# A change to a kernel

A Trainium2 kernel in raw Bass. Each change is traced through the code before it is run; then its result is given, and at the end why.

## The inputs

From the reference program:

~~~python
D_MODEL = 1024
BATCH = 1
SEQ = 512
DEPTH = 2
CHUNK = 64
Q_BLOCK = 128
EPS = 1e-6
SSD_HEAD_DIM = 64
SSD_WIDTH = D_MODEL // 2
SSD_HEADS = SSD_WIDTH // SSD_HEAD_DIM
SSD_GROUPS = 2
SSD_STATE = 64
CONV_WIDTH = 4
XBC_WIDTH = SSD_WIDTH + 2 * SSD_GROUPS * SSD_STATE
POOL_WINDOWS = (2, 4, 8, 16)
POOL_GROUPS = len(POOL_WINDOWS)
POOL_WIDTH = D_MODEL // 4
POOL_GROUP_DIM = POOL_WIDTH // POOL_GROUPS
SB_HEAD_DIM = 64
SB_WIDTH = D_MODEL // 4
SB_HEADS = SB_WIDTH // SB_HEAD_DIM
MIX_WIDTH = SSD_WIDTH + POOL_WIDTH + SB_WIDTH
IN_WIDTH = SSD_WIDTH + XBC_WIDTH + SSD_HEADS + POOL_WIDTH + 3 * SB_WIDTH
PEER_HEADS = 8
PEER_TOPK = 16
N_KEYS = 128
N_EXPERTS = N_KEYS * N_KEYS
PEER_QDIM = 256
PEER_HALF = PEER_QDIM // 2
PEER_BLOCK = 128
kernel_name = "hybrid_ssd_pool_stickbreak_peer"
_drawn_inputs = setup_inputs
def setup_inputs(seed: int = 0):
    key = jax.random.key(seed)
    ks = jax.random.split(key, 22)
    L, D = DEPTH, D_MODEL
    f32 = jnp.float32
    nrm = jax.random.normal
    dt0 = jnp.exp(jax.random.uniform(ks[9], (L, SSD_HEADS), f32,
                                     float(np.log(1e-3)), float(np.log(1e-1))))
    return {
        'x': nrm(ks[0], (BATCH, SEQ, D), f32),
        'c': nrm(ks[1], (BATCH, D), f32),
        'ada_w': nrm(ks[2], (L, D, 6 * D), f32) * (0.5 * D ** -0.5),
        'ada_b': nrm(ks[3], (L, 6 * D), f32) * 0.01,
        'mix_norm_g': 1.0 + 0.05 * nrm(ks[4], (L, D), f32),
        'ffn_norm_g': 1.0 + 0.05 * nrm(ks[5], (L, D), f32),
        'w_in': nrm(ks[6], (L, D, IN_WIDTH), f32) * D ** -0.5,
        'conv_w': nrm(ks[7], (L, CONV_WIDTH, XBC_WIDTH), f32) * CONV_WIDTH ** -0.5,
        'conv_b': nrm(ks[8], (L, XBC_WIDTH), f32) * 0.01,
        'dt_bias': dt0 + jnp.log(-jnp.expm1(-dt0)),
        'a_log': jnp.log(jax.random.uniform(ks[10], (L, SSD_HEADS), f32, 1.0, 16.0)),
        'd_skip': 1.0 + 0.05 * nrm(ks[11], (L, SSD_HEADS), f32),
        'ssd_norm_g': 1.0 + 0.05 * nrm(ks[12], (L, SSD_WIDTH), f32),
        'pool_w': nrm(ks[13], (L, POOL_GROUPS, POOL_GROUP_DIM, POOL_GROUP_DIM), f32) * POOL_GROUP_DIM ** -0.5,
        'pool_scale': 1.0 + 0.1 * nrm(ks[14], (L, POOL_WIDTH), f32),
        'w_out': nrm(ks[15], (L, MIX_WIDTH, D), f32) * MIX_WIDTH ** -0.5,
        'peer_wq': nrm(ks[16], (L, D, PEER_HEADS * PEER_QDIM), f32) * D ** -0.5,
        'peer_keys': nrm(ks[17], (L, PEER_HEADS, 2, N_KEYS, PEER_HALF), f32) * PEER_HALF ** -0.5,
        'peer_u': nrm(ks[18], (L, N_EXPERTS, D), f32) * D ** -0.5,
        'peer_v': nrm(ks[19], (L, N_EXPERTS, D), f32),
        'final_norm_g': 1.0 + 0.05 * nrm(ks[20], (D,), f32),
    }
def setup_inputs(seed=0):
    import zlib
    import numpy as np
    out = dict(_drawn_inputs(seed))
    spreads = {}
    factors = {'conv_b': 3.489}
    for name, (base, spread) in spreads.items():
        noise = np.random.default_rng([zlib.crc32(name.encode()), seed]).standard_normal(out[name].shape)
        drawn = base * np.exp(spread * noise) if base else spread * noise
        out[name] = jnp.asarray(drawn.astype(out[name].dtype))
    for name, factor in factors.items():
        out[name] = (out[name] * factor).astype(out[name].dtype)
    return out
~~~

## The kernel

This version passes the check below. Parts that the changes do not touch are left out, as marked.

~~~python
from contextlib import ExitStack
import concourse.bass as bass
from concourse import mybir
F32 = mybir.dt.float32
F32R = mybir.dt.float32r
U32 = mybir.dt.uint32
ALU = mybir.AluOpType
ACT = mybir.ActivationFunctionType
AX = mybir.AxisListType
P = 128
LAYERS = 2
D = 1024
KT = D // P
T = 512
# ... lines 15 to 21 left out
N_IN = 18
# ... lines 23 to 26 left out
N_KEYS = 128
OUT0 = N_IN
# ... lines 29 to 31 left out
STREAM = EV0 + N_KEYS
# ... lines 33 to 42 left out
FIRST_ADA = (0, 2, 1, 4, 3, 6, 5, 7)
assert sorted(FIRST_ADA) == list(range(KT))
# ... lines 45 to 71 left out
    if not GATE0 <= n < GATE1:
        return []
    i = n - GATE0
    first = i // 2 * 3 + i % 2
    return [q for q in ([first] if i % 2 == 0 else [first, first + 1]) if q < QUADS]
assert [q for n in range(N_KEYS) for q in quads_of(n)] == list(range(QUADS))
STORES = 4
STORE_KEYS = N_KEYS // STORES
def stores_of(n):
    return [(c, part) for c in range(GSTORED) for part in range(STORES)
            if (c + 1) * CHUNK_QUADS - 1 in quads_of(n - part)]
assert sum(len(stores_of(n)) for n in range(N_KEYS)) == GSTORED * STORES
RING = 5
UG = HK + EXTRA
GATHERS = 2 * UG
U_GATHERS = [0] * N_KEYS
for _n in range(GATHER0, GATE0):
    U_GATHERS[_n] = 2 if _n < GATHER0 + 4 else 1
for _n in range(GATE0, GATE1):
    U_GATHERS[_n] = 2 if len(quads_of(_n + 1)) < 2 or _n % GATE_LOOP == 0 or _n % 16 == 12 else 1
for _n in range(GATE1, N_KEYS - 1):
# ... lines 93 to 99 stand in the diff
          ("w_dt", KT * HEADS), ("pool_w", 2 * P)]
PCOL = {}
_c = 0
for _n, _w in PARAMS:
    PCOL[_n] = (_c, _w)
# ... lines 105 to 110 stand in the diff
Y_BANK = (3, 4, 5, 2)
ATT_BANK = (((2, 0), (3, 0), (4, 0), (3, 384)), ((5, 0), (6, 0), (7, 0), (6, 384)))
ATT_FROM = (2, 5)
ATT_OUT = (2, 2)
RHS_PARTS = 2 * KT + 1
HI_PARTS = 2 * KT + 5
SCORES = 5
OUT_PARTS = 12
class Steps:
    def __init__(self, eng, sem, settled=None):
        self.eng, self.sem, self.settled, self.n = eng, sem, settled, 0
    def settle(self):
        self.eng.sem_inc(self.settled, 1)
    def mark(self, ins):
        ins.then_inc(self.sem, 1)
        self.n += 1
        return self.n
    def link(self, ins):
        ins.then_inc(self.sem, 1)
        self.n += 1
        self.eng.wait_ge(self.sem, self.n)
def build(nc, xT, cT, final_g, adaw, wst, params, keysT, u_0, u_1, v_0, v_1, g_dram, a_dram, outT):
    u_rows, v_rows = (u_0, u_1), (v_0, v_1)
    ctx = ExitStack()
    with ctx:
# ... lines 136 to 160 left out
        hH = sb("hH", [P, KT, T], F32R)
        hL = sb("hL", [P, KT, T], F32R)
        w_raw = sb("w_raw", [P, RAWS, D])
        w_hi = [sb(f"w_hi{s}", [P, KT, P], F32R) for s in range(2)]
        w_lo = [sb(f"w_lo{s}", [P, KT, P], F32R) for s in range(2)]
# ... lines 166 to 196 left out
        pj = sb("pj", [P, N_IN, PJW], where=mixer)
# ... lines 198 to 237 left out
        sb("r_pad", [P, N_IN * PJW], where=router)
# ... lines 239 to 295 left out
        banks = ctx.enter_context(nc.psum_tensor("banks", [P, 8, T], F32))
        bank = [banks[:, i, :] for i in range(8)]
# ... lines 298 to 316 left out
        s_tile = sem("tile_done")
        s_taken = sem("tile_taken")
# ... lines 319 to 429 left out
        def _(sp):
# ... lines 431 to 434 left out
            def load_w(l, n):
                g = l * STREAM + n
# ... lines 437 to 464 left out
            for l in range(LAYERS):
                for n in range(0 if l > 0 else RAWS, STREAM):
# ... lines 467 to 483 left out
                    if EV0 + 6 <= n < STREAM - 2 and (n - EV0 + 2) % GROUP == 0:
# ... lines 485 to 494 left out
        def _(pool):
# ... lines 496 to 528 left out
            def lo(l, n):
                g = l * STREAM + n
                pool.wait_ge(s_tile, g - 1)
                pool.wait_ge(s_wh, g + 1)
                pool.tensor_tensor(w_lo[g % 2][:, :, :].rearrange("p a b -> p (a b)"), w_raw[:, g % RAWS, :],
                                   w_hi[g % 2][:, :, :].rearrange("p a b -> p (a b)").bitcast(F32),
                                   ALU.subtract).then_inc(s_wl, 1)
# ... lines 536 to 546 left out
            for l in range(LAYERS):
# ... lines 548 to 551 left out
                for n in range(POOL_LO0, POOL_LO1):
                    if n == POOL_LO0:
                        pool.wait_ge(s_wl, l * STREAM + n)
                    lo(l, n)
# ... lines 556 to 564 left out
        def _(act):
            steps = Steps(act, s_act)
            def hi(l, n):
                g = l * STREAM + n
                if g == LAYERS * STREAM:
                    return
                act.wait_ge(s_raw[g % RAWS], (g // RAWS + 1) * 16)
                if g >= 2:
                    act.wait_ge(s_tile, g - 1)
                nc.scalar.activation(w_hi[g % 2][:, :, :].rearrange("p a b -> p (a b)"), w_raw[:, g % RAWS, :],
                                     ACT.Copy).then_inc(s_wh, 1)
# ... lines 576 to 580 left out
            def norm_root(m):
                act.wait_ge(s_ssum, m + 1)
                seed_root(bank[3][:, 0:P], slice(0, P), eps_x, s_root)
            def root_table():
                nc.scalar.preload_act_table_set("natural_log_exp_and_others")
            def normed_hi(l, which):
                for k in range(KT):
                    act.wait_ge(s_nrm, l * 2 * KT + (which * KT + k + 1))
                    nc.scalar.activation(hH[:, k, :], h32[:, k, :], ACT.Identity,
                                         bias=mod[:, 3 * which, k:k + 1]).then_inc(s_hh, 1)
            def ada_rows(at, i):
                n = at * ADA_SETS + i
                act.wait_ge(s_adat, n * KT + KT)
                if n >= 2:
                    act.wait_ge(s_adam, n - 1)
                nc.scalar.activation(row_place(n), bank[ADA_BANK[at][i]][:, :], ACT.Copy).then_inc(s_arow, 1)
            act.wait_ge(s_cin, 16)
            nc.scalar.activation(tiny[:, 0, 0:KT], cond[:, :], ACT.Silu).then_inc(s_cond, 1)
            for l in range(LAYERS):
                root_table()
                for k in range(KT):
                    if l > 0:
                        act.wait_ge(s_x, (l - 1) * KT + k + 1)
# ... lines 604 to 615 stand in the diff
                normed_hi(l, 0)
                def conv_silu(j):
                    act.wait_ge(s_conv, l * CONVS + j + 1)
                    nc.scalar.activation(xbc[:, j, :], xbc[:, j, :], ACT.Silu).then_inc(s_xbc, 1)
                def seg_exp(tt):
                    for g in range(2):
                        act.wait_ge(s_seg, l * 8 + tt * 2 + g + 1)
                        nc.scalar.activation(seg[:, g, :], seg[:, g, :], ACT.Exp).then_inc(s_exp, 1)
                def att_exps(h):
                    act.wait_ge(s_zv, l * SCORES + h + 2)
                    if h >= 2:
                        act.wait_ge(s_nlk, l * 4 + h - 1)
                    else:
                        act.wait_ge(s_y, l * NT + NT)
                    steps.link(nc.scalar.activation(ez[h % 2][:, :], zs[h][:, :], ACT.Abs))
                    nc.scalar.activation(ez[h % 2][:, :], ez[h % 2][:, :], ACT.Exp, scale=-1.0).then_inc(s_ez, 1)
                def att_logs(h):
                    act.wait_ge(s_ez, l * 4 + h + 1)
                    nc.scalar.activation(ez[h % 2][:, :], ez[h % 2][:, :], ACT.Ln, bias=ones[:, 0:1]).then_inc(s_lg, 1)
                def tile_copy(n):
                    scale = HD ** -0.5 if n in (Q0, Q0 + PAIR) else 1.0
                    nc.scalar.activation(pj[:, n, PAD:PJW], bank[n % 2][:, :], ACT.Copy, scale=scale).then_inc(s_taken, 1)
                for n in range(N_IN - 1):
# ... lines 639 to 645 left out
                    hi(l, n + 2)
                    tile_copy(n)
                    if 1 <= n <= CONVS:
                        conv_silu(n - 1)
                    if n == 2:
                        act.wait_ge(s_dtg, l + 1)
                        nc.scalar.activation(dt_part, bank[4][:, :], ACT.Copy).then_inc(s_dtp, 1)
                    if n == 3:
                        act.wait_ge(s_dt1, l + 1)
                        nc.scalar.activation(tiny[:, 3, :], tiny[:, 2, :], ACT.Exp)
                        nc.scalar.activation(tiny[:, 4, 0:HEADS], pcol("a_log"), ACT.Exp).then_inc(s_dt2, 1)
                        act.wait_ge(s_dt3, l + 1)
                        nc.scalar.activation(tiny[:, 6, :], tiny[:, 5, :], ACT.Ln).then_inc(s_dt4, 1)
                    if l == 0 and n == KT + 1:
                        ada_rows(0, 1)
                    if n == Z0 + 4:
                        act.wait_ge(s_taken, l * TAKEN + Z0 + 4 + 2)
                        nc.scalar.activation(pj[:, Z0:Z0 + 4, PAD:PJW], pj[:, Z0:Z0 + 4, PAD:PJW], ACT.Silu).then_inc(s_zsi, 1)
                att_exps(0)
                att_exps(1)
                nc.scalar.preload_act_table_set("natural_log")
                att_logs(0)
# ... lines 668 to 676 stand in the diff
                seed_root(bank[1][:, 0:2 * P], slice(P, 3 * P), eps_y, s_yroot)
                act.wait_ge(s_pmv, l + 1)
                nc.scalar.activation(hH[:, 4:6, :], mixed[:, 4:6, :], ACT.Copy).then_inc(s_hh, 1)
                act.wait_ge(s_vt, l + 1)
                for j in range(2):
                    ins = nc.scalar.activation(v_tok[:, :, j * P:(j + 1) * P],
                                               bank[5 + j][:, :].rearrange("p (t c) -> p t c", t=NT), ACT.Copy)
                ins.then_inc(s_vtv, 1)
                def att_weights(h):
                    act.wait_ge(s_arg, l * 4 + h + 1)
                    nc.scalar.activation(arg[h % 2][:, :], arg[h % 2][:, :], ACT.Exp).then_inc(s_w, 1)
                for g in range(2):
                    act.wait_ge(s_ymix, l * 2 + g + 1)
                    nc.scalar.activation(hH[:, 2 * g:2 * g + 2, :], mixed[:, 2 * g:2 * g + 2, :], ACT.Copy).then_inc(s_hh, 1)
                att_weights(0)
                att_weights(1)
                att_exps(2)
                hi(l, OUT0 + 2)
                att_exps(3)
                nc.scalar.preload_act_table_set("natural_log")
                att_logs(2)
                att_logs(3)
                root_table()
                act.wait_ge(s_ayv, l * 2 + 1)
                nc.scalar.activation(hH[:, 6, :], mixed[:, 6, :], ACT.Copy).then_inc(s_hh, 1)
                hi(l, OUT0 + 3)
                att_weights(2)
                hi(l, OUT0 + 4)
                att_weights(3)
                hi(l, OUT0 + 5)
                act.wait_ge(s_ayv, l * 2 + 2)
                nc.scalar.activation(hH[:, 7, :], mixed[:, 7, :], ACT.Copy).then_inc(s_hh, 1)
                hi(l, OUT0 + 6)
                hi(l, OUT0 + 7)
                act.wait_ge(s_rhs, l * RHS_PARTS + KT + 1)
                for k in range(KT - 1):
                    act.wait_ge(s_taken, l * TAKEN + OUT0 + k + 3)
                    norm_square(k)
                    if k == 3:
# ... lines 716 to 723 stand in the diff
                    hi(l, WQ0 + n + 2)
                    act.wait_ge(s_sc, l * N_Q + n + 1)
                    nc.scalar.activation(qT[:, s, :], bank[s][:, :], ACT.Copy).then_inc(s_taken, 1)
                    if n == N_Q - 1:
                        nc.scalar.preload_act_table_set("gelu_and_others")
                    if l == 0 and n in (5, 9):
                        ada_rows(1, (n - 5) // 4)
                if l == 0:
                    ada_rows(1, 2)
                for n in range(N_KEYS):
                    for q in quads_of(n):
                        act.wait_ge(s_oh, l * QUADS + q + 1)
                        for t in range(QUAD):
                            oh = oneh[q % OH_SLOTS][:, 1, t, :]
                            ins = nc.scalar.activation(oh, oh, ACT.Copy, scale=idxT[:, 2, q * QUAD + t:q * QUAD + t + 1])
                        ins.then_inc(s_gh, 1)
                    hi(l, U0 + n + 2)
                    p = n // 2
                    if n % 2 == 0 and l * GROUPS + p // 2 > 0:
                        act.wait_ge(s_ast[p % 2], (l * GROUPS + p // 2) * 16)
                    nc.scalar.activation(act_out[:, p % 2, n % 2, :], bank[n % 2][:, 0:TD], ACT.Gelu).then_inc(s_taken, 1)
# ... lines 745 to 783 left out
                for b in range(N_KEYS):
# ... lines 785 to 787 left out
                    if b < N_KEYS - 1:
                        hi(l, EV0 + b + 2)
            root_table()
            for k in range(KT):
                act.wait_ge(s_x, (LAYERS - 1) * KT + k + 1)
                norm_square(k)
            norm_root(2 * LAYERS)
        @block.tensor
        def _(pe):
            mm = nc.tensor.matmul
            steps = Steps(pe, None, s_pset)
            def project(l, n, s, tokens=None):
                t = slice(0, T) if tokens is None else tokens
                pe.wait_ge(s_wh, l * STREAM + n + 1)
                pe.wait_ge(s_wl, l * STREAM + n + 1)
                pe.wait_ge(s_taken, l * TAKEN + n + 1)
                for k in range(KT):
                    for a, b in ((w_hi, hH), (w_hi, hL), (w_lo, hH)):
                        last = mm(bank[s][:, 0:t.stop - t.start], a[s][:, k, :], b[:, k, t],
                                  start=(k == 0 and a is w_hi and b is hH),
                                  stop=(k == KT - 1 and a is w_lo))
                last.then_inc(s_tile, 1)
            def project_pair(l, n, rhs):
# ... lines 811 to 825 stand in the diff
                        pe.wait_ge(s_sq, m * KT + k + 1)
                    elif k == 0:
                        pe.wait_ge(s_sq, m * KT + 4)
                    for j in range(NT):
                        last = mm(bank[3][32 * j:32 * j + 32, 0:P], ones[:, 0:32], h32[:, k, j * P:(j + 1) * P],
                                  start=(k == 0), stop=(k == KT - 1))
                last.then_inc(s_ssum, 1)
            def root_rows(out, c):
                for j in range(NT):
                    last = mm(out[:, j * P:(j + 1) * P], ident[:, 32 * j:32 * j + 1].broadcast_to([P, P]),
                              nrm[:, 2, c:c + P], start=True, stop=True)
                return last
            def norm_rows(m):
                pe.wait_ge(s_nroot, m + 1)
                root_rows(bank[2], 0).then_inc(s_rows, 1)
            pe.sem_inc(s_taken, 2)
            pe.sem_inc(s_scv, 2)
            pe.sem_inc(s_sc, 2)
            pe.sem_inc(s_gv, 2)
            pe.wait_ge(s_cond, 1)
            for l in range(LAYERS):
                def ada_chunk(at, c):
                    n = at * ADA_CHUNKS + c
                    i, k = c // KT, c % KT
                    if at == 0 and i >= 1 and k == 0:
                        pe.wait_ge(s_arow, i)
                    first, final = 0, KT - 1
                    if n < KT:
                        first, final = FIRST_ADA[0], FIRST_ADA[-1]
                    pe.wait_ge(*ada_sem(n))
                    for j in range(ADA_GROUPS):
                        last = mm(bank[ADA_BANK[at][i]][32 * j:32 * j + 32, :],
                                  tiny[:, 0, k:k + 1].broadcast_to([P, 32]),
                                  ada_place(n)[:, j * T:(j + 1) * T], start=(k == first), stop=(k == final))
                    last.then_inc(s_adat, 1)
                def modulation(at, i, b):
                    n = at * ADA_SETS + i
                    pe.wait_ge(s_arow, n + 1)
                    out = bank[b][:, i * 2 * KT:(i + 1) * 2 * KT].rearrange("p (j m) -> p m j", m=T // P)
                    for m in range(T // P):
                        ins = mm(out[:, m, :], row_place(n)[:, m * P:(m + 1) * P], ident[:, 0:P:P // ADA_GROUPS], start=True, stop=True)
                    ins.then_inc(s_adam, 1)
                if l == 0:
                    for c in FIRST_ADA[0:3]:
                        ada_chunk(0, c)
                    pe.wait_ge(s_const, 11)
                norm_groups(2 * l)
# ... lines 873 to 882 stand in the diff
                    ada_chunk(0, KT)
                dta = tiny[:, 7, :].rearrange("p (t h) -> p t h", t=NT)
                def dt_groups():
                    pe.wait_ge(s_h32, l + 1)
                    w_dt = PCOL["w_dt"][0]
                    for k in range(KT):
                        last = mm(bank[4][32 * (k % 4):32 * (k % 4) + 32, :],
                                  par[:, w_dt + k * HEADS:w_dt + k * HEADS + 32], h32[:, k, :],
                                  start=(k < 4), stop=(k >= 4))
                    last.then_inc(s_dtg, 1)
                def dt_tokens():
                    pe.wait_ge(s_dtp, l + 1)
                    if l == 0:
                        pe.wait_ge(s_const, 16)
                    for tt in range(NT):
                        last = mm(bank[4][:, tt * HEADS:(tt + 1) * HEADS], dt_part[:, tt * P:(tt + 1) * P], dt_sum,
                                  start=True, stop=True)
                    last.then_inc(s_dtm, 1)
                def decay_sums():
                    pe.wait_ge(s_dta, l + 1)
                    mm(bank[5][:, 64:96], tri_le[:, :], tiny[:, 7, :], start=True, stop=True)
                    mm(bank[5][:, 96:128], ones[:, :], tiny[:, 7, :], start=True, stop=True).then_inc(s_acs, 1)
# ... lines 905 to 917 left out
                def c_by_b():
# ... lines 919 to 921 left out
                    for g in range(2):
                        r = slice(64 * g, 64 * g + 64)
                        for tt in range(NT):
                            t = slice(tt * P, (tt + 1) * P)
                            last = mm(bank[5 - 2 * g][:, t], xbc[r, 4, t], xbc[r, 5, t], start=True, stop=True)
                        last.then_inc(s_cb, 1)
                def decay_rows(tt):
                    for g in range(2):
# ... lines 930 to 933 left out
                        for h in range(4):
                            last = mm(bank[2 if g == 0 else 6][:, h * P:(h + 1) * P],
# ... lines 936 to 938 left out
                def scan_step(tt):
# ... lines 940 to 944 left out
                    for g in range(2):
                        pe.wait_ge(s_sm, l * 8 + tt * 2 + g + 1)
                        for h in range(4):
                            hh = 4 * g + h
                            last = mm(bank[3][:, hh * HD:(hh + 1) * HD], smat[:, g, h * P:(h + 1) * P],
                                      xdt[:, tt, hh * HD:(hh + 1) * HD], start=True, stop=True)
                    if tt >= 1:
                        pe.wait_ge(s_st, l * 3 + tt)
                        for g in range(2):
                            r = slice(64 * g, 64 * g + 64)
                            last = mm(bank[4 + g][:, g * 256:(g + 1) * 256], xbc[r, 5, tt * P:(tt + 1) * P],
                                      state[r, :], start=True, stop=True)
                    if tt < NT - 1:
                        pe.wait_ge(s_xdd, l * 3 + tt + 1)
                        for g in range(2):
                            r = slice(64 * g, 64 * g + 64)
                            last = mm(bank[5][r, 0:256], b_tok[:, tt, r], xdd[:, g * 256:(g + 1) * 256],
# ... lines 962 to 971 left out
                def pool_mixed():
# ... lines 973 to 975 left out
                    for j in range(2):
                        last = mm(bank[2 + 4 * j][:, :], pw[:, j, :], pooled[:, j, :], start=True, stop=True)
                    last.then_inc(s_pm, 1)
                def score(h, i, b, o):
                    r = slice(64 * (h % 2), 64 * (h % 2) + 64)
                    j = h // 2 * PAIR
                    return mm(bank[b][:, o:o + W4[i]], pj[r, K0 + j, PAD + i * P:PAD + (i + 1) * P],
                              pj[r, Q0 + j, PAD + i * P:PJW], start=True, stop=True)
                for n in range(2, N_IN):
                    project(l, n, n % 2)
                    if l == 0 and n != KT + 1:
                        ada_chunk(0, KT + n - 1 if n <= KT else KT + n - 2)
# ... lines 988 to 1028 left out
                def att_scores():
                    pe.wait_ge(s_taken, l * TAKEN + N_IN + 2)
# ... lines 1031 to 1037 left out
                def att_sums(h, rows=range(NT)):
# ... lines 1039 to 1042 left out
                    for i in rows:
                        b, o = ATT_BANK[h % 2][i]
                        for j in range(i, NT):
                            last = mm(bank[b][:, o + (j - i) * P:o + W4[i]],
# ... lines 1047 to 1050 left out
                def att_out(p):
# ... lines 1052 to 1055 left out
                    for i in range(NT):
                        for h in range(2):
                            last = mm(bank[ATT_OUT[p]][64 * h:64 * h + 64, i * P:T],
# ... lines 1059 to 1062 left out
                def out_blocks(o, first, ks, t0):
                    for k in range(len(ks)):
                        b = o * len(ks) + k
                        t, c = OUT0 + t0 + b // KT, b % KT
                        if c == 0 or k == 0:
                            pe.wait_ge(s_wh, l * STREAM + t + 1)
                            pe.wait_ge(s_wl, l * STREAM + t + 1)
                        for a, r in ((w_hi, hH), (w_hi, hL), (w_lo, hH)):
                            last = mm(bank[o % 2][:, :], a[t % 2][:, c, :], r[:, ks[k], :],
                                      start=(k == 0 and a is w_hi and r is hH),
                                      stop=(k == len(ks) - 1 and a is w_lo))
                        if c == KT - 1:
                            last.then_inc(s_tile, 1)
# ... lines 1076 to 1096 left out
                pe.wait_ge(s_taken, l * TAKEN + N_IN + 2)
                for g in range(2):
                    for k in range(2):
                        for j in range(NT):
                            last = mm(bank[1][32 * j:32 * j + 32, g * P:(g + 1) * P], ones[:, 0:32],
# ... lines 1102 to 1134 left out
                if l == 0:
                    for c in range(2):
                        ada_chunk(1, c)
                norm_rows(2 * l + 1)
                if l == 0:
                    for c in range(2, GAP_ADA):
                        ada_chunk(1, c)
                pe.wait_ge(s_keys, (l + 1) * 16)
                def scores(n, s):
                    pe.wait_ge(s_taken, l * TAKEN + n + (WQ0 + 3))
                    pe.wait_ge(s_scv, l * N_Q + n + 1)
                    for tt in range(NT):
                        last = mm(bank[2 + s][:, tt * P:(tt + 1) * P], qT[:, s, tt * P:(tt + 1) * P],
# ... lines 1148 to 1150 left out
                for n in range(N_Q - 1):
# ... lines 1152 to 1154 left out
                    if l == 0:
                        for c in chunks_of(n):
                            ada_chunk(1, c)
# ... lines 1158 to 1172 left out
                def extra_rows():
                    pe.wait_ge(s_rt, l * (NT - 1) + 1)
                    mm(bank[3][:, 0:3 * HK], spread[0:32, :],
# ... lines 1176 to 1204 left out
                def gate_tiles(i, tiles):
                    for j in range(tiles):
                        u_tile(i * GATE_LOOP + (GATE0 + j), j % 2)
                        for u in quads_of(GATE0 + j):
# ... lines 1209 to 1211 left out
                            for t in range(QUAD):
                                last = mm(bank[2 + u % 2][:, t * P:(t + 1) * P], oneh[u % OH_SLOTS][:, 0, t, :],
# ... lines 1214 to 1218 left out
                for n in range(GATE0 + loops * GATE_LOOP, GATE1):
                    u_tile(n, n % 2)
                    for u in quads_of(n):
# ... lines 1222 to 1224 left out
                        for t in range(QUAD):
                            last = mm(bank[2 + u % 2][:, t * P:(t + 1) * P], oneh[u % OH_SLOTS][:, 0, t, :],
# ... lines 1227 to 1231 left out
                def v_block(b, j, first=False, final=False):
                    pe.wait_ge(s_wh, l * STREAM + b + (EV0 + 1))
                    pe.wait_ge(s_wl, l * STREAM + b + (EV0 + 1))
                    pe.wait_ge(s_coef, l * N_KEYS + b + 1)
                    for k in (2, 3, 4, 5, 6, 7, 0, 1) if first else range(KT):
                        if first and k < 2:
                            pe.wait_ge(s_taken, l * TAKEN + TAKEN + 1 + k)
                        for w, c in ((w_hi, c_hi), (w_hi, c_lo), (w_lo, c_hi)):
                            last = mm(bank[k][:, TG:T], w[j % 2][:, k, :], c[:, j, :],
                                      start=(first and w is w_hi and c is c_hi), stop=(final and w is w_lo))
                        if final:
                            if k == 0:
                                pe.wait_ge(s_gd, (l + 1) * GATHERS)
                            nc.tensor.transpose(bank[k][:, 0:P], vacc[:, k * P:(k + 1) * P], ident[:, :])
                            last = mm(bank[k][:, P:TG], vacc2[:, k * P:(k + 1) * P], token_of[:, :], start=True, stop=True)
                            if k < KT - 1:
                                last.then_inc(s_out, 1)
                    last.then_inc(s_tile, 1)
                pe.wait_ge(s_gv, l * QUADS + QUADS + 2)
                if l == 0:
                    pe.wait_ge(s_modr, 1)
                for j in range(GROUP):
                    v_block(j, j, first=(j == 0))
                with pe.Fori(1, GROUPS - 1) as g:
                    for j in range(GROUP):
                        v_block(g * GROUP + j, j)
                for j in range(GROUP):
                    v_block(N_KEYS - GROUP + j, j, final=(j == GROUP - 1))
            norm_groups(2 * LAYERS)
            norm_rows(2 * LAYERS)
        @block.vector
        def _(dve):
            steps = Steps(dve, s_dve, s_dset)
            link = steps.link
# ... lines 1266 to 1272 stand in the diff
                dve.wait_ge(s_wh, g + 1)
                v.tensor_tensor(w_lo[g % 2][:, :, :].rearrange("p a b -> p (a b)"), w_raw[:, g % RAWS, :],
                                w_hi[g % 2][:, :, :].rearrange("p a b -> p (a b)").bitcast(F32),
                                ALU.subtract).then_inc(s_wl, 1)
            def inv_root(psum, count, c):
                link(v.scalar_tensor_tensor(nrm[:, 3, c], nrm[:, 2, c], -0.5, nrm[:, 2, c], ALU.mult, ALU.mult))
                link(v.scalar_tensor_tensor(nrm[:, 3, c], psum, count * EPS, nrm[:, 3, c], ALU.add, ALU.mult))
                return v.scalar_tensor_tensor(nrm[:, 2, c], nrm[:, 3, c], 1.5, nrm[:, 2, c], ALU.add, ALU.mult)
            def normed(m):
                dve.wait_ge(s_root, m + 1)
                inv_root(bank[3][:, 0:P], D, slice(0, P)).then_inc(s_nroot, 1)
            def modulated(l, which):
                def scaled(k):
                    v.scalar_tensor_tensor(h32[:, k, :], x[:, k, :], gs[:, which, k:k + 1], bank[2][:, :],
                                           ALU.mult, ALU.mult).then_inc(s_nrm, 1)
                dve.wait_ge(s_rows, 2 * l + which + 1)
                scaled(0)
                scaled(1)
                for k in range(KT):
                    dve.wait_ge(s_hh, l * HI_PARTS + (which * (KT + 5) + k + 1))
                    v.scalar_tensor_tensor(hL[:, k, :], h32[:, k, :], mod[:, 3 * which, k:k + 1],
                                           hH[:, k, :].bitcast(F32), ALU.add, ALU.subtract).then_inc(s_rhs, 1)
# ... lines 1295 to 1301 left out
            v.reciprocal(inv_count[:, :, :], inv_count[:, :, :]).then_inc(s_const, 1)
            dve.wait_ge(s_const, 13)
            v.reduce_sum(dt_sum, ident[:, :].rearrange("p (j r) -> p r j", j=4)[:, 0:HEADS, :], AX.X).then_inc(s_const, 1)
            v.reduce_sum(slot_of[:, :], ident[:, :].rearrange("p (s j) -> p s j", s=PH), AX.X)
            v.reduce_sum(token_of[:, :], ident[:, :].rearrange("p (s j) -> p j s", s=PH), AX.X)
            v.memset(eps_x, D * EPS).then_inc(s_const, 1)
            v.memset(eps_y, 2 * P * EPS).then_inc(s_const, 1)
            v.memset(tiny[:, 15, 0:1], 0.0).then_inc(s_gate, 1)
            for l in range(LAYERS):
                dve.wait_ge(s_par, (l + 1) * 16)
                v.memset(pj[:, 0:CONVS, 0:PAD], 0.0)
                v.memset(pj[:, XP0:XP0 + 2, 0:PAD], 0.0)
                v.tensor_scalar(ssd_g, pcol("ssd_g"), (2.0 * P) ** 0.5, None, ALU.mult)
                if l == 0:
                    normed(0)
                    lo(0, 0)
                    lo(0, 1)
                    dve.wait_ge(s_adam, 1)
                m1 = mod[:, 0:2, :].rearrange("p a b -> p (a b)")
                sums = bank[4] if l == 0 else mod_raw
                link(v.tensor_tensor(m1, sums[:, 0:2 * KT], pcol("ada_b")[:, 0:2 * KT], ALU.add))
                link(v.scalar_tensor_tensor(gs[:, 0, :], mod[:, 1, :], 1.0, pcol("g_mix"), ALU.add, ALU.mult))
# ... lines 1324 to 1329 stand in the diff
                    ins = v.tensor_scalar(h32[:, k, :], h32[:, k, :], mod[:, 0, k:k + 1], None, ALU.add)
                ins.then_inc(s_h32, 1)
                q = lambda n: tiny[:, n, :]
                def conv(j):
                    dve.wait_ge(s_taken, l * TAKEN + (XS0 + j + 3))
                    src = lambda w: pj[:, XS0 + j, PAD - 3 + w:PJW - 3 + w]
                    link(v.tensor_scalar(xbc[:, j, :], src(0), cw[:, j, 0:1], pcol("conv_b")[:, j:j + 1],
                                         ALU.mult, ALU.add))
                    for w in (1, 2):
                        link(v.scalar_tensor_tensor(xbc[:, j, :], src(w), cw[:, j, w:w + 1], xbc[:, j, :],
                                                    ALU.mult, ALU.add))
                    v.scalar_tensor_tensor(xbc[:, j, :], src(3), cw[:, j, 3:4], xbc[:, j, :],
                                           ALU.mult, ALU.add).then_inc(s_conv, 1)
                def time_step_exp():
                    dve.wait_ge(s_dtm, l + 1)
                    bias = pcol("dt_bias").unsqueeze(1).broadcast_to([P, NT, HEADS])
                    link(v.tensor_tensor(q(1).rearrange("p (t h) -> p t h", t=NT),
                                         bank[4][:, 0:32].rearrange("p (t h) -> p t h", t=NT), bias, ALU.add))
                    v.scalar_tensor_tensor(q(2), q(1), -1.0, q(1), ALU.mult, ALU.min).then_inc(s_dt1, 1)
                    dve.wait_ge(s_dt2, l + 1)
                    v.tensor_scalar(q(5), q(3), 1.0, None, ALU.add).then_inc(s_dt3, 1)
                def time_step_log():
# ... lines 1352 to 1447 left out
                for n in range(N_IN):
# ... lines 1449 to 1483 left out
                    else:
                        lo(l, n + 2)
# ... lines 1486 to 1547 left out
                def mixed_low(part, a, b):
                    dve.wait_ge(s_hh, l * HI_PARTS + (KT + part))
                    return v.tensor_tensor(hL[:, a:b, :], mixed[:, a:b, :], hH[:, a:b, :].bitcast(F32), ALU.subtract)
                def out_part(k, n, in_tile, sem_out):
                    if in_tile:
                        dve.wait_ge(s_tile, l * STREAM + OUT0 + n)
# ... lines 1554 to 1570 left out
                lo(l, OUT0 + 1)
# ... lines 1572 to 1594 left out
                lo(l, OUT0 + 2)
                att_taken(0)
                att_keep(2)
                early_taken(2)
                att_keep(3)
                mixed_low(4, 6, 7)
                lo(l, OUT0 + 3)
                early_taken(3)
                att_arg(2)
                att_masked(2)
                lo(l, OUT0 + 4)
                early_taken(4)
                att_arg(3)
                att_masked(3)
                lo(l, OUT0 + 5)
                early_taken(5)
                early_taken(6)
                att_taken(1)
                mixed_low(5, 7, 8).then_inc(s_rhs, 1)
                lo(l, OUT0 + 6)
                early_taken(7)
                lo(l, OUT0 + 7)
# ... lines 1617 to 1624 stand in the diff
                                     ALU.add))
                v.tensor_copy(spread[:, :].rearrange("p (s j) -> p s j", s=PH),
                              ident[:, 0:EXTRA].unsqueeze(1).broadcast_to([P, PH, EXTRA]))
                v.tensor_copy(htok2[:, :].rearrange("p (k s j) -> p k s j", k=KT, s=PH),
                              h32[:, :, P:TG].unsqueeze(2).broadcast_to([P, KT, PH, EXTRA])).then_inc(s_hsh, 1)
                each = lambda f: [f(tt) for tt in range(NT)][-1]
                mark = steps.mark
                scored = lambda n, tt: bank[2 + n % 2][:, tt * P:(tt + 1) * P]
                rest = (sc2[:, :, :], cand2[:, 0:2, :].rearrange("p h (a b) -> p (h a) b", a=2))
                def index_rows(n):
                    return v.tensor_copy(topi[:, :, n:n + 1, :].rearrange("p t a k -> p t (a k)"), i16[:, n % 2, :, :])
                listed = 0
                lo(l, WQ0 + 2)
                for n in range(N_Q + 1):
                    first = second = 0
                    if n < N_Q - 1:
                        lo(l, WQ0 + n + 3)
                    if n < N_Q:
                        dve.wait_ge(s_sc, l * N_Q + n + 3)
                        steps.settle()
                        first = mark(each(lambda tt: v.max(topv[:, tt, n, 0:8], scored(n, tt))))
                    if n >= 2:
# ... lines 1647 to 1771 left out
                dve.wait_ge(s_wl, l * STREAM + POOL_LO1)
                for n in range(GATHER0, N_KEYS):
# ... lines 1774 to 1784 left out
                    lo(l, U0 + n + 2)
# ... lines 1786 to 1791 left out
                k = 0
                for b in range(N_KEYS):
                    if b + 2 < N_KEYS:
                        coefs(b + 2)
                    if b == 0:
                        dve.wait_ge(s_ga, l + 1)
                        link(v.tensor_tensor(gcoef[:, :], gcoef[:, :], ggate[:, :], ALU.mult))
                    for _ in range(V_GATHERS[b]):
                        gather_v(k)
                        k += 1
                    if b + 2 < N_KEYS:
                        coef_low(b + 2)
                    if b < N_KEYS - 2:
                        lo(l, EV0 + b + 2)
                assert k == UG
                for k in range(KT):
                    if k < KT - 1:
                        dve.wait_ge(s_out, l * (KT - 1) + k + 1)
                    else:
                        dve.wait_ge(s_tile, l * STREAM + STREAM)
                    v.scalar_tensor_tensor(x[:, k, :], bank[k][:, :], mod[:, 5, k:k + 1], x[:, k, :],
                                           ALU.mult, ALU.add).then_inc(s_x, 1)
# ... lines 1814 to 1820 stand in the diff
            dve.wait_ge(s_rows, 2 * LAYERS + 1)
            for k in range(KT):
                v.scalar_tensor_tensor(x[:, k, :], x[:, k, :], fin_g[:, k:k + 1], bank[2][:, :],
                                       ALU.mult, ALU.mult).then_inc(s_fin, 1)
def kernel(**inputs):
    import numpy as np
    import concourse.bacc as bacc
    from concourse.bass_utils import run_bass_kernel_spmd
    a = {k: np.asarray(v) for k, v in inputs.items()}
    L = LAYERS
    def cols(v, n=KT):
        return v.reshape(L, n, P).transpose(0, 2, 1)
    def tiles(w):
        return w.reshape(L, KT, P, -1, P).transpose(0, 3, 2, 1, 4)
    w_in = a["w_in"]
    dt0 = 1280
    z_end, xp_end = 4 * P, dt0 + HEADS + 2 * P
    head_cols = lambda part, j: w_in[:, :, xp_end + part * 2 * P + j * P:xp_end + part * 2 * P + (j + 1) * P]
    w_cols = np.concatenate([w_in[:, :, z_end:dt0], w_in[:, :, dt0 + HEADS:xp_end], w_in[:, :, :z_end],
                             head_cols(0, 0), head_cols(1, 0), head_cols(2, 0), head_cols(2, 1),
                             head_cols(0, 1), head_cols(1, 1)], axis=2)
    blocks = a["w_out"].reshape(L, KT, P, KT, P).transpose(0, 3, 1, 2, 4)
# ... lines 1843 to 1848 left out
    stream = np.concatenate([tiles(w_cols), out_tiles(range(0, EARLY_K)), out_tiles(range(EARLY_K, KT)), tiles(a["peer_wq"]), u, ev],
                            axis=1).reshape(L, STREAM, P, D)
# ... lines 1851 to 1882 left out
~~~

## The check

Each version is built for the chip and then run in the instruction-level simulator with its race detector on. The run must end, and the outputs must be finite and agree with the reference within bounds. A version can fail by a data race, a semaphore race, a deadlock, NaN or inf, wrong values, a read of memory that it has not written, or a refusal by the build. The simulator fills memory that was never written with NaN and refuses most reads of bytes that still belong to an earlier tile. The race detector takes semaphore waits and drains, with what follows from them, as order. Queue order serves between TensorE's matmuls and transposes, except in the row-tile case below; on another engine it does not order a compute instruction's write after an earlier compute instruction's read, whatever the distance. It also counts as data races, when nothing orders them, two engines on one PSUM bank and 32-partition quadrant, reads included; two matmuls from different row tiles of one tiling mode into one bank and quadrant; and two Pool instructions in which different Q7 cores both read or both write the same 16 partitions, the cores being counted from each operand's start partition. A wait on an engine's compute instruction covers its earlier compute instructions. Most reads of SBUF or PSUM bytes last written under another tensor's name are refused, padding included.

## Change 1, to the kernel above

~~~diff
--- before.py
+++ after.py
@@ -93,7 +93,7 @@
     U_GATHERS[_n] = 2 if _n % 3 == 2 else 1
 U_GATHERS[GATHER0] += UG - sum(U_GATHERS)
 assert sum(U_GATHERS) == UG and U_GATHERS[N_KEYS - 1] == 0, sum(U_GATHERS)
-V_GATHERS = [0] + [2 if _b % 7 == 2 else 1 for _b in range(1, N_KEYS - 1)] + [0]
+V_GATHERS = [0] + [2 if _b % 8 == 3 or _b % 64 == 34 else 1 for _b in range(1, N_KEYS - 1)] + [0]
 assert sum(V_GATHERS) == UG
 PARAMS = [("ada_b", 48), ("g_mix", KT), ("g_ffn", KT), ("conv_w", 24), ("conv_b", 6), ("ssd_g", 4),
           ("pool_scale", 2), ("d_skip", 4), ("dt_bias", HEADS), ("a_log", HEADS),
@@ -105,6 +105,7 @@
     _c += _w
 NPAR = _c
 GAP_ADA = 5
+PAIR_K = 5
 def chunks_of(n):
     return [GAP_ADA + 2 * n, GAP_ADA + 2 * n + 1] if n < 4 else [n + 9]
 assert [c for n in range(N_Q - 1) for c in chunks_of(n)] == list(range(GAP_ADA, ADA_CHUNKS))
@@ -604,12 +605,12 @@
                     elif k % (KT // 2) == 0:
                         act.wait_ge(s_in[k // (KT // 2)], 16)
                     norm_square(k)
-                if l > 0:
-                    hi(l, 1)
                 if l == 0:
                     act.wait_ge(s_const, 16)
                 norm_root(2 * l)
-                if l == 0:
+                if l > 0:
+                    hi(l, 1)
+                else:
                     hi(0, 0)
                     ada_rows(0, 0)
                     hi(0, 1)
@@ -668,9 +669,9 @@
                 att_logs(1)
                 act.wait_ge(s_ygv, l * 4 + 4)
                 nc.scalar.activation(y_tok[:, :, :], xbc[:, 0:4, :], ACT.Square).then_inc(s_ysq, 1)
+                tile_copy(N_IN - 1)
                 root_table()
                 hi(l, OUT0 + 1)
-                tile_copy(N_IN - 1)
                 if l == 0:
                     ada_rows(0, 2)
                 act.wait_ge(s_yss, l + 1)
@@ -716,8 +717,8 @@
                         hi(l, WQ0)
                 act.wait_ge(s_taken, l * TAKEN + WQ0 + 2)
                 norm_square(KT - 1)
+                norm_root(2 * l + 1)
                 hi(l, WQ0 + 1)
-                norm_root(2 * l + 1)
                 normed_hi(l, 1)
                 for n in range(N_Q):
                     s = n % 2
@@ -811,15 +812,15 @@
                 pe.wait_ge(s_wh, l * STREAM + n + 2)
                 pe.wait_ge(s_wl, l * STREAM + n + 2)
                 pe.wait_ge(s_taken, l * TAKEN + n + 2)
-                for k in range(KT):
+                both = [(k, s) for k in range(PAIR_K) for s in range(2)]
+                for k, s in both + [(k, s) for s in range(2) for k in range(PAIR_K, KT)]:
                     pe.wait_ge(s_rhs, rhs + k + 1)
-                    for s in range(2):
-                        for a, b in ((w_hi, hH), (w_hi, hL), (w_lo, hH)):
-                            last = mm(bank[s][:, :], a[s][:, k, :], b[:, k, :],
-                                      start=(k == 0 and a is w_hi and b is hH),
-                                      stop=(k == KT - 1 and a is w_lo))
-                        if k == KT - 1:
-                            last.then_inc(s_tile, 1)
+                    for a, b in ((w_hi, hH), (w_hi, hL), (w_lo, hH)):
+                        last = mm(bank[s][:, :], a[s][:, k, :], b[:, k, :],
+                                  start=(k == 0 and a is w_hi and b is hH),
+                                  stop=(k == KT - 1 and a is w_lo))
+                    if k == KT - 1:
+                        last.then_inc(s_tile, 1)
             def norm_groups(m):
                 for k in range(KT):
                     if k >= 4:
@@ -873,10 +874,11 @@
                 if l == 0:
                     ada_chunk(0, FIRST_ADA[3])
                 if l == 0:
-                    for c in FIRST_ADA[4:]:
+                    for c in FIRST_ADA[4:7]:
                         ada_chunk(0, c)
                 norm_rows(2 * l)
                 if l == 0:
+                    ada_chunk(0, FIRST_ADA[7])
                     modulation(0, 0, 4)
                 project_pair(l, 0, l * RHS_PARTS)
                 if l == 0:
@@ -1266,7 +1268,7 @@
             v = nc.vector
             def lo(l, n):
                 g = l * STREAM + n
-                if g == LAYERS * STREAM or g == LAYERS * STREAM + 1:
+                if g == LAYERS * STREAM:
                     return
                 if g >= 2:
                     dve.wait_ge(s_tile, g - 1)
@@ -1324,6 +1326,7 @@
                 link(v.tensor_scalar(gs[:, 0, :], gs[:, 0, :], float(D) ** 0.5, None, ALU.mult))
                 if l > 0:
                     normed(2 * l)
+                    lo(l, 1)
                 modulated(l, 0)
                 dve.wait_ge(s_rhs, l * RHS_PARTS + KT)
                 for k in range(KT):
@@ -1617,8 +1620,8 @@
                 for k in range(N_OUT):
                     late_taken(k)
                 lo(l, WQ0)
+                normed(2 * l + 1)
                 lo(l, WQ0 + 1)
-                normed(2 * l + 1)
                 modulated(l, 1)
                 dve.wait_ge(s_rhs, l * RHS_PARTS + RHS_PARTS)
                 link(v.tensor_tensor(h32[:, :, 0:TG], h32[:, :, 0:TG], mod[:, 3, :].unsqueeze(2).broadcast_to([P, KT, TG]),
@@ -1814,7 +1817,6 @@
                 dve.wait_ge(s_x, (l + 1) * KT)
                 v.memset(tiny[:, 15, 0:1], 0.0).then_inc(s_gate, 1)
                 lo(l, STREAM)
-                lo(l, STREAM + 1)
             dve.wait_ge(s_fgin, 16)
             link(v.tensor_scalar(fin_g[:, :], fin_g[:, :], float(D) ** 0.5, None, ALU.mult))
             normed(2 * LAYERS)
~~~

### Trace

**Step 1. The hunks.**
- `V_GATHERS`: which `b` folds two v gathers.
- `PAIR_K = 5`: new constant.
- ACT, layer start: `hi(l, 1)` goes behind `norm_root(2 * l)` for l > 0.
- ACT: `tile_copy(N_IN - 1)` goes in front of `root_table()` and `hi(l, OUT0 + 1)`; bank 1, `pj[:, 17]`, `s_taken`.
- ACT: `norm_root(2l+1)` before `hi(l, WQ0 + 1)`.
- PE `project_pair`: new (k, s) order, banks 0 and 1, `s_rhs`, `s_tile`.
- PE: `FIRST_ADA[7]` behind `norm_rows(2 * l)`; ada bank, bank 2, `s_adat`.
- DVE `lo`: guard for `LAYERS * STREAM + 1` dropped.
- DVE: `lo(l, 1)` after `normed(2 * l)` for l > 0.
- DVE: `normed(2l+1)` before `lo(l, WQ0 + 1)`.
- DVE, layer end: `lo(l, STREAM + 1)` removed.

**Step 2. Gather counts.** The assert needs `sum(V_GATHERS) == UG`. Old: 126 entries plus b = 2, 9, ..., 121, which is 18 doubles, so 144. New: b % 8 == 3 gives 3, 11, ..., 123, 16 values; b % 64 == 34 gives 34 and 98, both 2 mod 8, so disjoint. Again 18, sum 144. First and last entries stay 0, and `assert k == UG` holds. Each `gather_v(k)` keeps its order; some come a block or so later or earlier. The body of `gather_v` and the Pool side are left out.

**Step 3. Moved `hi(1, 1)` and `lo(1, 1)`.** Can they wait on each other? For l = 1, g = STREAM + 1. ACT now does norm_square 0..7, `norm_root(2)` waiting `s_ssum`, then `hi(1, 1)` waiting `s_raw` and `s_tile >= STREAM`. DVE does `normed(2)`, waiting `s_root` from `norm_root(2)`, then `lo(1, 1)`, waiting `s_wh >= STREAM + 2` from `hi(1, 1)`. PE norm_groups(2) needs only `s_sq`. No cycle: squares, ssum, root, normed, and hi meanwhile. `modulated(1, 0)` then waits `s_rows`, which PE gives after `s_nroot`, raised before `lo(1, 1)`. `project_pair` waits `s_wl` for STREAM + 2, supplied before any `s_rhs`.

The order of `s_wl` increments stays 0, 1, 2...: `lo(0, STREAM)` is (1, 0), then (1, 1), then `lo(l, n + 2)`. Could SP stall? `load_w`'s slot rule and the parameter load are left out; `lo(1, 1)` now follows the wait on `s_par` for layer 1, so a raw slot is freed later. No printed line puts that load behind the slot.

**Step 4. The dropped guard.** Who can still call `lo` with g = 2*STREAM + 1? The gather loop reaches U0 + 129 and the EV loop EV0 + 127, both inside the stream; then `lo(l, STREAM)` gives 2*STREAM in the last layer and returns. The removed call was the only other one.

**Step 5. Square roots before the weight splits.** Did `norm_root` lean on the `s_tile` wait in `hi`? It reads bank 3 under `s_ssum >= m + 1` and writes `nrm[:, 2, 0:P]`, last read by PE in an earlier matmul. PE's `s_ssum` increment follows that matmul, and the Trainium skill's TensorE page has matmuls start and complete in program order, so the wait covers the read. For m = 2l + 1, DVE's `normed` needs `s_root`, now earlier; `lo(l, WQ0 + 1)` needs `hi(l, WQ0 + 1)`, directly behind on ACT. PE needs that weight only in its next pair. No loop.

**Step 6. `project_pair` order.** The list is (0,0), (0,1), ..., (4,0), (4,1), then (5,0), (6,0), (7,0), (5,1), (6,1), (7,1). Each bank gets k 0..7 once; `start` at k = 0 with w_hi and hH, `stop` at k = 7 with w_lo. Banks differ, so one group's start does not clear the other's bits. The `s_rhs` threshold falls back from 8 to 6 on bank 1, already satisfied. `s_tile` rises at (7,0) and (7,1), tile n first.

Now tile n ends 9 matmuls before tile n + 1. `hi(l, n + 2)` then overwrites `w_hi[0]`, which the remaining matmuls do not read: they use `a[1]`. `tile_copy(0)` reads bank 0 while PE writes bank 1: different banks. All eight hH and hL slices are produced before ACT and DVE reach what follows tile n, so no wait closes a cycle.

**Step 7. The last first-set ada chunk.** PE order: chunks 0,2,1,4,3,6,5, `norm_rows(0)`, chunk 7, `modulation(0, 0, 4)`. `final` is `FIRST_ADA[-1]` = 7, still last. `norm_rows(0)` waits `s_nroot`, from DVE `normed(0)`, from ACT `norm_root(0)`, which stands before `ada_rows(0, 0)`. So ACT's wait for `s_adat >= 8` does not block PE, and `lo(0, 1)` sits behind it on DVE after `normed(0)`. No cycle.

`norm_rows` writes all of bank 2 with `start=True`. Were the ada accumulator there, its seven partial sums would be overwritten. `ADA_BANK` is left out. The line `if at == 0 and i >= 1 and k == 0: pe.wait_ge(s_arow, i)` points to one bank serving sets 0, 1, 2, and sets 1 and 2 accumulate through the projection loop, where bank 2 takes `decay_rows`. Bank 2 is thus very unlikely.

**Step 8. `tile_copy(17)` before its `hi`.** `tile_copy` has no wait of its own: it reads `bank[n % 2]`. In the loop `hi(l, n + 2)` gives it: g - 1 = l*STREAM + n + 1, tile n done. For 17 that was `hi(l, 19)`, `s_tile >= l*STREAM + 18`. Now the last `hi` in front is `hi(l, 18)`, for tile 16 only. Does anything between order tile 17?

In front stand `att_exps` with `s_y >= l*NT + NT`, and `act.wait_ge(s_ygv, l * 4 + 4)`. The latter is DVE's gated y in `xbc[:, 0:4, :]`, in feature layout. `scan_step` leaves y per token in bank 3, so PE must turn it round, into `Y_BANK = (3, 4, 5, 2)`, after all four scan steps, and DVE must wait on that. If PE issues these turns after `project(l, 17)`, its completion order makes `s_ygv` cover tile 17. Bodies at each n follow `project(l, n, n % 2)`, so even a turn in the body of n = 17 comes later. The lines that place it (988 to 1028) and DVE's `s_ygv` lines are left out. The four scans lie behind conv, segment exponentials and decay rows, and the y turn ends that chain, so a place behind project 17 is likely but not printed.

**Step 9. Effects of the earlier copy.** `s_taken` reaches l*TAKEN + 20 sooner. Its printed waiters, `att_scores` and the y group sums into bank 1, each want exactly that copy finished. ACT's Copy with scale 1.0 (17 is neither Q0 nor Q0 + PAIR if Q0 = 12 and PAIR = 4) needs no particular table, since the Trainium skill's ScalarE page has copy in every set.

**Step 10. Weighing.** Counts, accumulation flags and wait chains hold on the printed lines. The riskiest new access is ACT's read of bank 1 in `tile_copy(N_IN - 1)`; the line that should close it is `act.wait_ge(s_ygv, l * 4 + 4)`, through DVE and PE's in-order matmuls. Should PE turn y before project 17, a data race on bank 1 would be met. The forecast is a pass, with that as the main reserve.

Verdict before the run: it passes the check (chance of passing: 77 in 100).

### Result

The version failed with a data race.

~~~text
PsumBankConflict: PSUM bank conflict (core 0): Activation READ(banks) and the earlier PE WRITE(banks) both use PSUM bank 1, partitions 0-31, and nothing orders them: the earlier instruction is PE instruction #708 and engine Activation is only synchronized with PE instructions through #684.
Prior Instruction I-10502 :  PE Matmult out=[dt.float32@banks_set+512:[[4096, 128], [1, 512]]] in=[dt.float32r@hH_set+3584:[[4096, 128], [1, 512]], dt.float32r@w_lo1_set+896:[[1024, 128], [1, 128]]] start_tensor_calc=False stop_tensor_calc=True tile_size=(128, 128) tile_position=(0, 0)  update:S[tile_done]++1
Current Instruction I-5242 : ACT Activation out=[dt.float32@pj_set+8992:[[9504, 128], [1, 512]]] in=[dt.float32@banks_set+512:[[4096, 128], [1, 512]], 0, 1, 0] func=ActivationFunctionType.Copy  update:S[tile_taken]++1
~~~

## Trying a fix

Step 8 found this: `pj_set+8992` is tile 17's slice, and PE #708 is its closing k = 7 matmul into bank 1, while ACT's waits reach only #684. The copy needs `s_tile >= l * STREAM + N_IN` in front of it.

~~~diff
--- before.py
+++ after.py
@@ -670,4 +670,5 @@
                 act.wait_ge(s_ygv, l * 4 + 4)
                 nc.scalar.activation(y_tok[:, :, :], xbc[:, 0:4, :], ACT.Square).then_inc(s_ysq, 1)
+                act.wait_ge(s_tile, l * STREAM + N_IN)
                 tile_copy(N_IN - 1)
                 root_table()
~~~

Matmuls complete in order, so the count `l * STREAM + 18` covers every write of tile 17, and the early copy stays early. The next `hi(l, OUT0 + 1)` waits for the same count, and only `root_table()` used to stand between, so no new cycle arises. What remains is a second fault that the race hid: the layer 1 slot order around `lo(l, 1)`, the moved gathers or the left-out `ADA_BANK`. A pass is likely. Chance of passing: 85 in 100.

The patched version passed the check.

The run confirms that a wait for tile 17 in front of the copy closes the fault; the patched version was not run on a chip. The patch cures the fault and adds no more order than the copy needs. The copy still stands ahead of `root_table()` and `hi(l, OUT0 + 1)`, so no part of the change is given up. The other hunks passed only together with this one, and no run tested them alone.

## Why change 1 failed

`tile_copy(N_IN - 1)` carries no wait of its own, and a read of a PSUM bank must be ordered behind the matmul that writes it. Before the change `act.wait_ge(s_tile, g - 1)` in `hi(l, OUT0 + 1)` gave that order. A chip could be harmed: the Trainium skill's PSUM page says an engine read meeting a TensorE write in one bank and quadrant raises an error and returns wrong data, and the copy could take an unfinished sum.

The trace in hindsight. Step 8 found the right place and the lost wait, with the right numbers, but then took `act.wait_ge(s_ygv, l * 4 + 4)` as the likely cover. It supposed that PE turns y after `project(l, 17)`, and said itself that nothing printed places it there. The run shows that this wait does not reach tile 17's last matmul.

What was printed told against closing: the only stated order from tile 17 to the copy was `s_tile >= g - 1` in `hi(l, OUT0 + 1)`, now behind the copy, and no printed line ahead of it replaces it. If `Y_BANK = (3, 4, 5, 2)` names the banks of the y turns, as its name suggests (its use is left out), they have no need of tile 17's bank.

Step 10 named the data race on bank 1 as its reserve, yet weighed it as a pass. Its sentence that the wait chains hold on the printed lines is false for this copy. Step 9's point, that the waiters of `s_taken` want the copy finished, is true but concerns what comes after the copy, not the write before it. The counts in steps 2 and 6 hold, and the patched version keeps those hunks.

To carry over. When a read without its own wait is moved ahead of a call whose wait happened to cover the producing write, here a matmul into PSUM, compare the semaphore threshold still ahead of it with the data it reads; a wait on another chain counts only if the code shows that what it waits for is ordered behind that write.
